# A change to a kernel

A Trainium2 kernel in raw Bass. Each change is traced through the code before it is run; then its result is given, and at the end why.

## The inputs

From the reference program:

~~~python
D_MODEL = 1024
BATCH = 1
SEQ = 1024
DEPTH = 1
DEC_BATCH = 8
DEC_SEQ = 4
PAST_LEN = 8192
PAGE_SIZE = 128
POOL_WIDTH = D_MODEL // 2
POOL_WINDOWS = (2, 4, 8, 16)
N_POOL_GROUPS = len(POOL_WINDOWS)
POOL_GROUP = POOL_WIDTH // N_POOL_GROUPS
POOL_PAD = max(POOL_WINDOWS) - 1
N_HEADS = 8
N_KV_HEADS = 2
HEAD_DIM = 64
GQA_GROUP = N_HEADS // N_KV_HEADS
ATTN_WIDTH = N_HEADS * HEAD_DIM
WINDOW = 128
ATTN_BLOCK = 128
D_FF = 4 * D_MODEL
RMS_EPS = 1e-6
NEG_INF = -1e30
IN_SIZES = (POOL_WIDTH, ATTN_WIDTH, N_KV_HEADS * HEAD_DIM, N_KV_HEADS * HEAD_DIM, D_MODEL, D_MODEL)
IN_SPLITS = tuple(int(s) for s in np.cumsum(IN_SIZES)[:-1])
IN_WIDTH = int(sum(IN_SIZES))
kernel_name = "hybrid_pool_swa_gated_decoder_step"
_drawn_inputs = setup_inputs
def setup_inputs(seed: int = 0) -> dict:
    key = jax.random.key(seed)
    ks = jax.random.split(key, 24)
    f32 = jnp.float32
    nrm = lambda k, shape, s: jax.random.normal(k, shape, f32) * s
    return {
        "x_prompt": nrm(ks[0], (BATCH, SEQ, D_MODEL), 1.0),
        "x_sample": nrm(ks[1], (DEC_BATCH, DEC_SEQ, D_MODEL), 1.0),
        "cache_k": nrm(ks[2], (DEPTH, DEC_BATCH, WINDOW, N_KV_HEADS, HEAD_DIM), 1.0),
        "cache_v": nrm(ks[3], (DEPTH, DEC_BATCH, WINDOW, N_KV_HEADS, HEAD_DIM), 1.0),
        "state_pool": nrm(ks[4], (DEPTH, DEC_BATCH, POOL_PAD, POOL_WIDTH), 1.0),
        "c_prompt": nrm(ks[5], (BATCH, D_MODEL), 1.0),
        "c_sample": nrm(ks[6], (DEC_BATCH, D_MODEL), 1.0),
        "w_ada": nrm(ks[7], (DEPTH, D_MODEL, 6 * D_MODEL), 0.5 * D_MODEL ** -0.5),
        "b_ada": nrm(ks[8], (DEPTH, 6 * D_MODEL), 0.01),
        "norm1_g": 1.0 + nrm(ks[9], (DEPTH, D_MODEL), 0.05),
        "w_in": nrm(ks[10], (DEPTH, D_MODEL, IN_WIDTH), D_MODEL ** -0.5),
        "w_pool": nrm(ks[11], (DEPTH, N_POOL_GROUPS, POOL_GROUP, POOL_GROUP), POOL_GROUP ** -0.5),
        "pool_scale": 1.0 + nrm(ks[12], (DEPTH, POOL_WIDTH), 0.1),
        "attn_sinks": nrm(ks[13], (DEPTH, N_HEADS), 1.0),
        "w_a": nrm(ks[14], (DEPTH, POOL_WIDTH, D_MODEL), POOL_WIDTH ** -0.5),
        "w_b": nrm(ks[15], (DEPTH, ATTN_WIDTH, D_MODEL), ATTN_WIDTH ** -0.5),
        "w_out": nrm(ks[16], (DEPTH, D_MODEL, D_MODEL), D_MODEL ** -0.5),
        "norm2_g": 1.0 + nrm(ks[17], (DEPTH, D_MODEL), 0.05),
        "w_up": nrm(ks[18], (DEPTH, D_MODEL, D_FF), D_MODEL ** -0.5),
        "w_down": nrm(ks[19], (DEPTH, D_FF, D_MODEL), D_FF ** -0.5),
        "final_g": 1.0 + nrm(ks[20], (D_MODEL,), 0.05),
    }
def setup_inputs(seed=0):
    import zlib
    import numpy as np
    out = dict(_drawn_inputs(seed))
    spreads = {}
    factors = {'b_ada': 3.522, 'pool_scale': 3.581, 'attn_sinks': 8.0, 'norm2_g': 2.732}
    for name, (base, spread) in spreads.items():
        noise = np.random.default_rng([zlib.crc32(name.encode()), seed]).standard_normal(out[name].shape)
        drawn = base * np.exp(spread * noise) if base else spread * noise
        out[name] = __import__('jax').numpy.asarray(drawn.astype(out[name].dtype))
    for name, factor in factors.items():
        out[name] = (out[name] * factor).astype(out[name].dtype)
    return out
~~~

## The kernel

This version passes the check below. Parts that the changes do not touch are left out, as marked.

~~~python
import concourse.bass as bass
from concourse import mybir
from contextlib import ExitStack
F32 = mybir.dt.float32
F32R = mybir.dt.float32r
ALU = mybir.AluOpType
ACT = mybir.ActivationFunctionType
AX = mybir.AxisListType
P = 128
D = 1024
DK = D // P
TP = 1024
NB, NT = 8, 4
TS = NB * NT
T = TP + TS
TW = (384, 384, 288)
TC = (0, 384, 768)
TM = max(TW)
BLK = TP // P
HD, NH, NKV = 64, 8, 2
G = NH // NKV
# ... lines 22 to 24 left out
NG = 4
PAD = 15
NMOD = 6 * DK
NC = 1 + NB
CW = 32
SK = NB * WIN + TS
EPS = 1e-6
SCALE = HD ** -0.5
Q0, U0, KZ, VZ = 0, 4, 8, 9
Z_ROW = (KZ, VZ, 0, 1, 2, 3, 4, 5, 6, 7)
N_Z, N_G, N_AB, N_O, N_F = 10, 16, 8, 8, 64
W_Z = 0
W_P = W_Z + N_Z
W_G = W_P + 1
W_AB = W_G + N_G
W_O = W_AB + N_AB
W_F = W_O + N_O
N_W = W_F + N_F
def unit_dmas(u):
    if 2 <= u < 6:
        return 2
    return 3 if W_AB <= u < W_O else 1
def landed(u):
    return 16 * sum(unit_dmas(v) for v in range(u % 2, u + 1, 2))
def wait(eng, sem, value):
    if value > 0:
        eng.wait_ge(sem, value)
class Chain:
    def __init__(self, eng, sem):
        self.eng, self.sem, self.k = eng, sem, 0
    def step(self, ins):
        self.k += 1
        ins.then_inc(self.sem, 1)
        self.eng.wait_ge(self.sem, self.k)
class Banks:
    def __init__(self):
        self.n, self.of = [0] * 8, {}
    def take(self, bank, name):
        n = self.n[bank]
        self.n[bank] += 1
        self.of[name] = (bank, n)
        return n
def hybrid_decoder_step(nc, a, outs):
    y_p, y_s, nk_p, nv_p, npool_p, nk_s, nv_s, npool_s = outs
    ctx = ExitStack()
    with ctx:
        def sem(name):
            return ctx.enter_context(nc.semaphore(name))
# ... lines 73 to 75 left out
        def at(name, offset, shape, dt=F32):
            size = 4
            for s in shape[1:]:
                size *= s
            assert offset % 32 == 0 and offset + size <= arena_bytes, (name, offset, size)
            return nc.alloc_sbuf_tensor_at(name, shape, dt, offset=arena_at + offset)
        ROW = 4 * T
        RA, RB, RC, RD = 0, 8 * ROW, 16 * ROW, 32 * ROW
        RE = RC + 10 * ROW
# ... lines 85 to 98 left out
        mod = small("mod", [P, NMOD, NC])
        vec = small("vec", [P, 68])
        ident = small("ident", [P, P])
        ones = small("ones", [P, P])
        gain1 = small("gain1", [P, DK, NC])
        gain2 = small("gain2", [P, DK, NC])
        pool_s = small("pool_s", [P, NG, NB, PAD + NT])
# ... lines 106 to 136 left out
        h_hi = at("h_hi", RA, [P, DK, T], F32R)
        h_lo = at("h_lo", RB, [P, DK, T], F32R)
# ... lines 139 to 145 left out
        xT = at("xT", RC, [P, DK, T])
# ... lines 147 to 153 left out
        w0_hi = at("w0_hi", RC + 8 * ROW, [P, DK, P], F32R)
        w0_lo = at("w0_lo", RC + 8 * ROW + 4096, [P, DK, P], F32R)
        c_row = at("c_row", RE, [P, D])
# ... lines 157 to 165 stand in the diff
        vc = at("vc", RE + 4096, [P, NB, P])
        bias_s = at("bias_s", RE + 8192, [P, NKV, SK])
        vs_lo = at("vs_lo", RE, [P, NB, P], F32R)
        vs_hi = at("vs_hi", RE + 8192, [P, NB, P], F32R)
        kv_out = at("kv_out", RE + 20480, [P, 512])
        qs_hi = at("qs_hi", RE + 22528, [P, 4, TS], F32R)
        qs_lo = at("qs_lo", RE + 23040, [P, 4, TS], F32R)
        vn_hi = at("vn_hi", RE + 23552, [P, P], F32R)
        vn_lo = at("vn_lo", RE + 24064, [P, P], F32R)
        pr = at("pr", RE, [P, 2, G, 2 * P])
# ... lines 176 to 182 stand in the diff
        pst_hi = at("pst_hi", RD + 17408, [P, 9, P], F32R)
        pst_lo = at("pst_lo", RD + 22016, [P, 9, P], F32R)
        q_hi = at("q_hi", RD, [P, 4, P], F32R)
        q_lo = at("q_lo", RD + 2048, [P, 4, P], F32R)
# ... lines 187 to 205 left out
        psum = ctx.enter_context(nc.psum_tensor("psum", [P, 8, 512], F32))
        gates_d = nc.dram_tensor("gates_scratch", [8, P, 2, T], F32, kind="Internal").ap()
        xT_d = nc.dram_tensor("xT_scratch", [P, DK, T], F32, kind="Internal").ap()
        ready = [sem(f"ready{b}") for b in range(8)]
        free = [sem(f"free{b}") for b in range(8)]
        w_in = [sem("w_in0"), sem("w_in1")]
        w_hi_done, w_lo_done = sem("w_hi_done"), sem("w_lo_done")
        c_in, v_in, s_in, tab_in = sem("c_in"), sem("v_in"), sem("s_in"), sem("tab_in")
        const_done, c_sig, c_silu, pad_done = sem("const_done"), sem("c_sig"), sem("c_silu"), sem("pad_done")
# ... lines 215 to 223 stand in the diff
        kv_copied, ks_hi_done, ks_done, qs_done, vs_done = sem("kv_copied"), sem("ks_hi_done"), sem("ks_done"), sem("qs_done"), sem("vs_done")
        ss_nmax, ss_exp, ss_p, pst_hi_done = sem("ss_nmax"), sem("ss_exp"), sem("ss_p"), sem("pst_hi_done")
        qk_hi_done, qk_lo_done = sem("qk_hi_done"), sem("qk_lo_done")
        nmax_done, exp_done, p_done = sem("nmax_done"), sem("exp_done"), sem("p_done")
        g_saved = [sem("g_saved0"), sem("g_saved1")]
        d_hi_done, d_lo_done = sem("d_hi_done"), sem("d_lo_done")
        s_hi_done, s_lo_done = sem("s_hi_done"), sem("s_lo_done")
# ... lines 231 to 241 left out
        take, turn = banks.take, banks.of
# ... lines 243 to 245 left out
        def weights(u):
# ... lines 247 to 254 left out
            slot = u % 2 if u < W_P else (u - 1) % 2
# ... lines 256 to 264 left out
        def _(pe):
            mm = nc.tensor.matmul
# ... lines 267 to 270 left out
            def tile(name, bank, t, u, xhi, xlo, ks=range(DK)):
                whi, wlo = weights(u)
                wait(pe, free[bank], take(bank, name))
                for k in ks:
# ... lines 275 to 292 stand in the diff
                n = 3 if g < 2 else 2
                last = mm(psum[:, g, 0:n * P], ones[:, :], diag1[:, 3 * g:3 * g + n, :], start=True, stop=True)
                if g == 2:
                    last = mm(psum[:, g, n * P:TW[2]], ones[0:TS, :], diag1[0:TS, BLK, 0:TS], start=True, stop=True)
                last.then_inc(ready[g], 1)
            for b in range(BLK + 1):
                rows = P if b < BLK else TS
                pe.wait_ge(x_land[b], 16)
                for hf in range(2):
                    bank = 4 + 2 * (b % 2) + hf
                    wait(pe, free[bank], take(bank, ("x", b, hf)))
                    for q in range(4):
# ... lines 305 to 344 stand in the diff
                        last = mm3(psum[:, 3 * s + t, 0:TW[t]], weights(s)[0][:, k, :], weights(s)[1][:, k, :], h_hi[:, k, cols(t)], h_lo[:, k, cols(t)], k == 0, k == DK - 1)
# ... lines 346 to 353 stand in the diff
                    if hf == 0:
                        pe.wait_ge(kvc_in, 32)
                    for q in range(4):
                        last = nc.tensor.transpose(psum[:, 3 + hf, q * P:(q + 1) * P], kc[:, 4 * hf + q, :], ident[:, :])
                    last.then_inc(ready[3 + hf], 1)
                wait(pe, free[5], take(5, "kv"))
# ... lines 360 to 370 left out
            def sample_probs(kv):
                pe.wait_ge(ss_p, kv + 1)
                for q, bank in enumerate((4, 5, 3)):
# ... lines 374 to 377 left out
                    last.then_inc(ready[bank], 1)
            def sample_weigh(kv):
                for q in range(3):
                    copied(("st", kv, q))
                pe.wait_ge(vs_done, 1)
                wait(pe, free[6], take(6, ("so", kv)))
                for c in range(NB):
                    mm3(psum[:, 6, 0:P], vs_hi[:, c, :], vs_lo[:, c, :], pst_hi[:, c, :], pst_lo[:, c, :], c == 0, False)
# ... lines 386 to 401 stand in the diff
                        sample_scores(0)
                    if i == 16:
# ... lines 404 to 429 left out
            def turn_probs(i, kv):
                pe.wait_ge(p_done, 2 * i + kv + 1)
                for kk in ([1] if i == 0 else [0, 1]):
                    bank = 3 + 2 * kv + kk
                    wait(pe, free[bank], take(bank, ("pt", i, kv, kk)))
                    for c in range(G):
                        last = nc.tensor.transpose(psum[:, bank, c * P:(c + 1) * P], pr[:, kv, c, kk * P:(kk + 1) * P], ident[:, :])
                    last.then_inc(ready[bank], 1)
# ... lines 438 to 448 left out
            def pool_map(g):
                pe.wait_ge(w_lo_done, W_P + 1)
                pe.wait_ge(d_lo_done, g + 1)
                for t in range(3):
                    wait(pe, free[t], take(t, ("pool", g, t)))
                    mm3(psum[:, t, 0:TW[t]], wp_hi[:, g, :], wp_lo[:, g, :], d_hi[:, cols(t)], d_lo[:, cols(t)], True, True).then_inc(ready[t], 1)
            for i in range(BLK):
                u = W_G + 2 * i
                turn_values(i)
                scores(i)
# ... lines 459 to 474 stand in the diff
                    for g in range(NG):
                        last = nc.tensor.transpose(psum[0:PAD, 3, g * P:(g + 1) * P], pool_last[:, g, :], ident[:, :])
                    last.then_inc(ready[3], 1)
                    wait(pe, free[4], take(4, "pool_tail"))
                    for g in range(NG):
                        last = nc.tensor.transpose(psum[0:NB * PAD, 4, g * P:(g + 1) * P], pool_tail[:, g, :], ident[:, :])
                    last.then_inc(ready[4], 1)
# ... lines 482 to 577 left out
                    tile(("last", t, j), j % 3, t, W_F + f, ff_hi, ff_lo)
# ... lines 579 to 584 left out
        def _(act):
            fn = nc.scalar.activation
            def there(name):
                bank, n = turn[name]
                act.wait_ge(ready[bank], n + 1)
                return free[bank]
# ... lines 591 to 593 left out
            def split_hi(u):
                act.wait_ge(w_in[u % 2], landed(u))
                if held_before(u) is not None:
                    there(last_of[held_before(u)])
                fn(weights(u)[0][:, 0:(NG if u == W_P else DK), :], w_raw[u % 2][:, 0:(NG if u == W_P else DK), :], ACT.Copy).then_inc(w_hi_done, 1)
            act.dma_start(c_row[0:1, :], a["c_prompt"]).then_inc(c_in, 16)
            act.dma_start(c_row[1:NC, :], a["c_sample"]).then_inc(c_in, 16)
            for r0, n, name in ((0, NMOD, "b_ada"), (NMOD, DK, "norm1_g"), (NMOD + DK, DK, "norm2_g"), (NMOD + 2 * DK, NG, "pool_scale")):
                act.dma_start(v_row[r0:r0 + n, :], a[name].rearrange("o (j p) -> (o j) p", p=P)).then_inc(v_in, 16)
            act.dma_start(s_row[0:NB * PAD, :], a["state_pool"][0].rearrange("b r c -> (b r) c")).then_inc(s_in, 16)
            act.dma_start(sink_p[:, :], a["attn_sinks"][0].partition_broadcast(P)).then_inc(tab_in, 16)
            for g in range(G):
                act.dma_start(sink_s[g * TS:(g + 1) * TS, :], a["attn_sinks"][0].rearrange("(v g) -> g v", g=G)[g].partition_broadcast(TS), allow_slow_non_contiguous=True).then_inc(tab_in, 16)
# ... lines 607 to 618 stand in the diff
                    done = there(("x", b, hf))
                    fn(xT[:, 4 * hf:4 * hf + 4, b * P:b * P + n], psum[:, 4 + 2 * (b % 2) + hf, :].rearrange("p (j c) -> p j c", c=P)[:, :, 0:n], ACT.Copy).then_inc(done, 1)
# ... lines 621 to 647 stand in the diff
                fn(z[:, Z_ROW[u], cols(t)], psum[:, turn["z", u, t][0], 0:TW[t]], ACT.Copy).then_inc(done, 1)
            for u in range(2):
# ... lines 650 to 656 stand in the diff
                fn(ps[:, kv, :], ps[:, kv, :], ACT.Exp, bias=nmx[:, kv, 0:1], accum_out=rsum[:, kv, 0:1])
# ... lines 658 to 671 stand in the diff
                        fn(ks_hi[:, 0:NB * WIN].rearrange("p (b k) -> p b k", b=2), psum[:, 3:5, :], ACT.Copy).then_inc(ks_hi_done, 1)
                        fn(ks_hi[:, NB * WIN:SK], z[:, KZ, TP:T], ACT.Copy).then_inc(ks_hi_done, 1)
                        done = there("kv")
                        fn(kv_out[:, 0:256], psum[:, 5, 0:256], ACT.Copy).then_inc(kv_copied, 1)
                        fn(kv_out[0:TS, 256:512], psum[0:TS, 5, 256:512], ACT.Copy).then_inc(done, 1)
# ... lines 677 to 693 left out
            def gate_copy(i, which, t):
                done = there(("g", W_G + 2 * i + which, t))
                wait(act, g_saved[which], 16 * i)
                fn(g_out[:, which, cols(t)], psum[:, t, 0:TW[t]], ACT.Copy).then_inc(done, 1)
# ... lines 698 to 703 left out
            def pt_copy(i, kv):
                kk0 = 1 if i == 0 else 0
                if i:
                    there(("o", i - 1))
                for kk in range(kk0, 2):
                    done = there(("pt", i, kv, kk))
                    fn(pT[:, kv, kk, :], psum[:, 3 + 2 * kv + kk, :], ACT.Copy).then_inc(done, 1)
            for i in range(BLK):
                u = W_G + 2 * i
                split_hi(u + 1)
                done = there(("v", i))
                fn(v_tok[:, i % 2, :], psum[:, 7, 0:P], ACT.Copy).then_inc(done, 1)
                exps(i, 0)
# ... lines 717 to 731 stand in the diff
                        fn(z[:, U0 + i - 1, cols(t)], psum[:, t, 0:TW[t]], ACT.Identity, scale=vec[:, NMOD + 2 * DK + i - 1:NMOD + 2 * DK + i]).then_inc(done, 1)
                if i < 4:
# ... lines 734 to 739 stand in the diff
                    done = there("pool_tail")
                    fn(pools_out[0:NB * PAD, :], psum[0:NB * PAD, 4, :], ACT.Copy).then_inc(done, 1)
            def gate_sig(j):
                act.wait_ge(g_back[j % 2], 16 * (j // 2 + 1))
                fn(g_in[:, j % 2, :, :], g_in[:, j % 2, :, :], ACT.Sigmoid).then_inc(sig_done, 1)
# ... lines 745 to 747 left out
            for k in range(4):
                fn(a_hi[:, k, :], z[:, U0 + k, :], ACT.Copy).then_inc(s_hi_done, 1)
            freed(("o", BLK - 1))
            for k in range(4):
# ... lines 752 to 758 stand in the diff
                    split_hi(W_AB + j + 1)
# ... lines 760 to 767 stand in the diff
                fn(h2_hi[:, j, TC[t]:TC[t] + n], nrm2[:, j % 2, 0:n], ACT.Identity, bias=mod[:, 3 * DK + j, 0:1]).then_inc(n2_hi, 1)
            def r2_copy(t):
                done = there(("R2", t))
                fn(R[:, cols(t)], psum[:, 7, 0:TW[t]], ACT.Copy).then_inc(done, 1)
# ... lines 772 to 836 left out
        def _(dve):
            tt, ts_, stt = nc.vector.tensor_tensor, nc.vector.tensor_scalar, nc.vector.scalar_tensor_tensor
            ch = Chain(dve, dve_c)
            def f(t):
                return t.bitcast(F32)
            def there(name):
                bank, n = turn[name]
                dve.wait_ge(ready[bank], n + 1)
                return free[bank]
# ... lines 846 to 874 left out
            dve.wait_ge(const_done, 4)
            for b in range(9):
# ... lines 877 to 879 left out
                if b in (4, 7):
                    dve.wait_ge(rms_done, b // 3)
# ... lines 882 to 897 stand in the diff
                dve.wait_ge(n_hi, j + 1)
                stt(h_lo[:, j, 0:TP], nrm[:, j % 2, :], mod[:, j, 0:1], f(h_hi[:, j, 0:TP]), ALU.add, ALU.subtract).then_inc(h_done, 1)
            for hf in range(2):
                freed(("x", 7, hf))
# ... lines 902 to 915 stand in the diff
                u = z[:, U0 + g, :]
                for t in range(3):
                    freed(("z", 6 + g, t))
                us = u[:, TP:T].rearrange("p (b t) -> p b t", t=NT)
                ch.step(nc.vector.tensor_copy(pool_last[:, g, :], u[:, TP - PAD:TP]))
                ch.step(nc.vector.tensor_copy(pool_s[:, g, :, PAD:PAD + NT], us))
                cur, cur_s, lag = u[:, 0:TP], pool_s[:, g, :, :], 1
                bufs, bufs_s = [win_a, win_b], [win_sa, win_sb]
                while lag < w:
                    new, new_s = bufs[0][:, :], bufs_s[0][:, :, :]
                    bufs.reverse()
                    bufs_s.reverse()
                    tt(new[:, lag:TP], cur[:, lag:TP], cur[:, 0:TP - lag], ALU.add)
                    nc.vector.tensor_copy(new[:, 0:lag], cur[:, 0:lag])
                    ch.step(tt(new_s[:, :, 2 * lag - 1:], cur_s[:, :, 2 * lag - 1:], cur_s[:, :, lag - 1:PAD + NT - lag], ALU.add))
                    cur, cur_s, lag = new, new_s, 2 * lag
                ch.step(tt(cur[:, 0:16], cur[:, 0:16], inv_cnt[:, g, :], ALU.mult))
                tt(u[:, 0:16], cur[:, 0:16], u[:, 0:16], ALU.subtract)
                stt(u[:, 16:TP], cur[:, 16:TP], 1.0 / w, u[:, 16:TP], ALU.mult, ALU.subtract)
                stt(us, cur_s[:, :, PAD:PAD + NT], 1.0 / w, us, ALU.mult, ALU.subtract).then_inc(pool_done, 1)
                dve.wait_ge(pool_done, g + 1)
# ... lines 937 to 947 left out
            def sample_norm(kv):
# ... lines 949 to 951 left out
                ts_(ps[:, kv, :], ps[:, kv, :], rden[:, kv, 0:1], None, ALU.mult).then_inc(ss_p, 1)
            def sample_probs_lo(kv):
# ... lines 954 to 957 left out
                tt(pst_lo[0:TS, NB, :], psum[0:TS, 3, 0:P], f(pst_hi[0:TS, NB, :]), ALU.subtract).then_inc(done3, 1)
            dve.wait_ge(tab_in, 16 * 6)
# ... lines 960 to 968 stand in the diff
                            done = free[turn["kc", hf][0]]
                            tt(ks_lo[:, 512 * hf:512 * hf + 512], psum[:, 3 + hf, :], f(ks_hi[:, 512 * hf:512 * hf + 512]), ALU.subtract).then_inc(done, 1)
                        tt(ks_lo[:, NB * WIN:SK], z[:, KZ, TP:T], f(ks_hi[:, NB * WIN:SK]), ALU.subtract).then_inc(ks_done, 1)
                        dve.wait_ge(bs_in, 16)
# ... lines 973 to 1013 left out
            for i in range(BLK):
# ... lines 1015 to 1017 left out
                split_lo(u + 1)
                soft_b(i, 0)
# ... lines 1020 to 1031 stand in the diff
                dve.wait_ge(s_hi_done, k + 1)
                src, hi, lo = (z[:, U0 + k, :], a_hi[:, k, :], a_lo[:, k, :]) if k < 4 else (z[:, Q0 + k - 4, :], o_hi[:, k - 4, :], o_lo[:, k - 4, :])
                tt(lo, src, f(hi), ALU.subtract).then_inc(s_lo_done, 1)
# ... lines 1035 to 1049 left out
            def add_gated(name, j, t, gate_chunk, res):
# ... lines 1051 to 1053 left out
                c0 = TC[t]
# ... lines 1055 to 1160 left out
        def _(pool):
            tt = nc.gpsimd.tensor_tensor
            cp = nc.gpsimd.tensor_copy
            ch = Chain(pool, pool_c)
            def f(t):
                return t.bitcast(F32)
            def there(name):
                bank, n = turn[name]
                pool.wait_ge(ready[bank], n + 1)
            def freed(name):
                bank, n = turn[name]
                pool.wait_ge(free[bank], n + 1)
            ch.step(nc.gpsimd.memset(ident[:, :], 0.0))
            nc.gpsimd.affine_select(out=ident[:, :], in_=ident[:, :], compare_op=ALU.not_equal, fill=1.0, base=0, pattern=[[-1, P]],
                                    channel_multiplier=1).then_inc(const_done, 1)
            nc.gpsimd.memset(c_pad[:, :, :], 0.0).then_inc(const_done, 1)
# ... lines 1177 to 1185 stand in the diff
                if g == 2:
                    last = tt(ssq[0:TS, BLK:BLK + 1], rms[0:TS, BLK:BLK + 1], half[0:TS, 0:1], ALU.pow)
# ... lines 1188 to 1191 left out
            def norm_samples(src, gain, dst_hi, dst_lo, shift, j0, j1, done):
                def v(t):
                    return t.rearrange("p j (b t) -> p j b t", t=NT)
                j, n = slice(j0, j1), j1 - j0
                smp, flat = smp_t[:, j, :, :], smp_t[:, j, :, :].rearrange("p j b t -> p j (b t)")
                ch.step(tt(smp, v(src[:, j, TP:T]), gain[:, j, 1:NC].unsqueeze(3).to_broadcast([P, n, NB, NT]), ALU.mult))
                ch.step(tt(flat, flat, R[:, TP:T].unsqueeze(1).to_broadcast([P, n, TS]), ALU.mult))
                ch.step(tt(smp, smp, mod[:, shift + j0:shift + j1, 1:NC].unsqueeze(3).to_broadcast([P, n, NB, NT]), ALU.add))
                ch.step(cp(dst_hi[:, j, TP:T], flat))
                tt(dst_lo[:, j, TP:T], flat, f(dst_hi[:, j, TP:T]), ALU.subtract).then_inc(done, 1)
# ... lines 1202 to 1210 stand in the diff
            freed("kv")
            ch.step(cp(vn_hi[0:TS, :], kv_out[0:TS, 3 * P:4 * P]))
# ... lines 1213 to 1215 left out
            pool.wait_ge(kvc_in, 32)
            ch.step(cp(vs_hi[:, :, :], vc[:, :, :]))
            tt(vs_lo[:, :, :], vc[:, :, :], f(vs_hi[:, :, :]), ALU.subtract).then_inc(vs_done, 1)
# ... lines 1219 to 1248 left out
        def _(sp):
            def there(name):
                bank, n = turn[name]
                sp.wait_ge(ready[bank], n + 1)
# ... lines 1253 to 1260 left out
            def load_unit(u):
# ... lines 1262 to 1282 left out
                else:
                    g, j = (u - W_F) // 16, (u - W_F) % 16
                    if j < 8:
                        whole(u, a["w_up"][0][:, (8 * g + j) * P:(8 * g + j + 1) * P])
                    else:
# ... lines 1288 to 1327 stand in the diff
            freed("kv")
            sp.dma_start(nk_p[0, 0].rearrange("w h d -> w (h d)"), kv_out[:, 0:P]).then_inc(sent_kv, 16)
            sp.dma_start(nv_p[0, 0].rearrange("w h d -> w (h d)"), kv_out[:, P:2 * P]).then_inc(sent_kv, 16)
            for new, c in ((nk_s, 2 * P), (nv_s, 3 * P)):
                for b in range(NB):
                    sp.dma_start(new[0, b, WIN - NT:WIN].rearrange("w h d -> w (h d)"), kv_out[b * NT:(b + 1) * NT, c:c + P]).then_inc(sent_kv, 16)
# ... lines 1334 to 1396 left out
def _shape_tables(np):
# ... lines 1398 to 1401 left out
    row = np.arange(P)
# ... lines 1403 to 1429 left out
~~~

## The check

Each version is built for the chip and then run in the instruction-level simulator with its race detector on. The run must end, and the outputs must be finite and agree with the reference within bounds. A version can fail by a data race, a semaphore race, a deadlock, NaN or inf, wrong values, a read of memory that it has not written, or a refusal by the build. The simulator fills memory that was never written with NaN and refuses most reads of bytes that still belong to an earlier tile.

## Change 1, to the kernel above

~~~diff
--- before.py
+++ after.py
@@ -157,9 +157,8 @@
         c_sil = at("c_sil", RE + 4096, [P, D])
         nrm = at("nrm", RE, [P, 2, TP])
         diag1 = at("diag1", RE + 12288, [P, 9, P])
-        ada_row = at("ada_row", RE + 16896, [P, 2, 2 * P])
+        ada_row = at("ada_row", RE + 16896, [P, 2, P])
         c_pad = at("c_pad", RE + 18944, [P, DK, CW])
-        fold = at("fold", RE + 19968, [P, NC])
         v_row = at("v_row", RE + 20480, [P, P])
         s_row = at("s_row", RE + 20992, [P, PW])
         kc = at("kc", RE, [P, NB, P])
@@ -176,7 +175,7 @@
         pT = at("pT", RE + 8192, [P, NKV, 2, G * P])
         d_hi = at("d_hi", RE + 16384, [P, T], F32R)
         d_lo = at("d_lo", RE + 20608, [P, T], F32R)
-        ada_p = [at(f"ada_p{s}", RD + 1024 + 8192 * s, [P, DK, 2 * P]) for s in range(4)]
+        ada_p = [at(f"ada_p{s}", RD + 1024 + 16384 * s, [P, DK, 4 * P]) for s in range(2)]
         ks_hi = at("ks_hi", RD, [P, SK], F32R)
         ks_lo = at("ks_lo", RD + 4224, [P, SK], F32R)
         ps = at("ps", RD + 8448, [P, 2, SK])
@@ -215,9 +214,9 @@
         x_land = [sem(f"x_land{b}") for b in range(9)]
         x_sq, xt_saved = sem("x_sq"), sem("xt_saved")
         ms_done, rms_done, diag_done = sem("ms_done"), sem("rms_done"), sem("diag_done")
-        ada_in = [sem(f"ada_in{s}") for s in range(4)]
+        ada_in = [sem(f"ada_in{s}") for s in range(2)]
         ada_rest = [sem(f"ada_rest{s}") for s in range(2)]
-        fold_done, gain_done = sem("fold_done"), sem("gain_done")
+        gain_done = sem("gain_done")
         n_tmp, n_hi, h_done, hs_done = sem("n_tmp"), sem("n_hi"), sem("h_done"), sem("hs_done")
         kvc_in, bs_in, bp_in, sent, sent_kv = sem("kvc_in"), sem("bs_in"), sem("bp_in"), sem("sent"), sem("sent_kv")
         pool_done, tail_done = sem("pool_done"), sem("tail_done")
@@ -275,18 +274,19 @@
                     last = mm3(psum[:, bank, 0:TW[t]], whi[:, k, :], wlo[:, k, :], xhi[:, k - ks[0], cols(t)], xlo[:, k - ks[0], cols(t)], k == ks[0], k == ks[-1])
                 last.then_inc(ready[bank], 1)
                 last_of[u] = name
+            def turn_vectors():
+                pe.wait_ge(c_silu, 1)
+                take(3, "cv")
+                for j in range(DK):
+                    nc.tensor.transpose(psum[:, 3, 16 * j:16 * j + NC], c_sil[0:NC, j * P:(j + 1) * P], ident[0:NC, 0:NC])
+                pe.wait_ge(v_in, 64)
+                nc.tensor.transpose(psum[:, 3, P:P + 68], v_row[0:68, :], ident[0:68, 0:68]).then_inc(ready[3], 1)
+                pe.wait_ge(s_in, 16)
+                take(2, "state")
+                for g in range(NG):
+                    last = nc.tensor.transpose(psum[:, 2, 120 * g:120 * g + 120], s_row[0:120, g * P:(g + 1) * P], ident[0:120, 0:120])
+                last.then_inc(ready[2], 1)
             pe.wait_ge(const_done, 4)
-            pe.wait_ge(c_silu, 1)
-            take(3, "cv")
-            for j in range(DK):
-                nc.tensor.transpose(psum[:, 3, 16 * j:16 * j + NC], c_sil[0:NC, j * P:(j + 1) * P], ident[0:NC, 0:NC])
-            pe.wait_ge(v_in, 64)
-            nc.tensor.transpose(psum[:, 3, P:P + 68], v_row[0:68, :], ident[0:68, 0:68]).then_inc(ready[3], 1)
-            pe.wait_ge(s_in, 16)
-            take(2, "state")
-            for g in range(NG):
-                last = nc.tensor.transpose(psum[:, 2, 120 * g:120 * g + 120], s_row[0:120, g * P:(g + 1) * P], ident[0:120, 0:120])
-            last.then_inc(ready[2], 1)
             def spread(g):
                 wait(pe, free[g], take(g, ("R", g)))
                 pe.wait_ge(diag_done, g + 1)
@@ -305,40 +305,41 @@
                         j = 4 * hf + q
                         last = nc.tensor.transpose(psum[:, bank, q * P:q * P + rows], x_in[b][0:rows, j * P:(j + 1) * P], ident[0:rows, 0:rows])
                     last.then_inc(ready[bank], 1)
+                if b == 4:
+                    turn_vectors()
                 if b in (5, 8):
                     spread(b // 3 - 1)
-            def ada_rows(name, slot, bank):
-                wait(pe, free[bank], take(bank, name))
+            def ada_rows(name, slot):
+                wait(pe, free[6], take(6, name))
                 for k in range(DK):
-                    q = k % 4
-                    last = mm(psum[CW * q:CW * q + CW, bank, 0:2 * P], c_pad[:, k, :], ada_p[slot][:, k, :], start=k < 4, stop=k >= 4)
-                last.then_inc(ready[bank], 1)
+                    for q in range(4):
+                        last = mm(psum[CW * q:CW * q + CW, 6, 0:P], c_pad[:, k, :], ada_p[slot][:, k, q * P:(q + 1) * P], start=k == 0, stop=k == DK - 1)
+                last.then_inc(ready[6], 1)
             def copied(name):
                 b, n = turn[name]
                 pe.wait_ge(free[b], n + 1)
-            def ada_fold(name, s, row, bank):
-                copied(row)
-                wait(pe, free[bank], take(bank, name))
-                for q in range(2):
-                    last = mm(psum[:, bank, 16 * q:16 * q + NC], ada_row[:, s, q * P:(q + 1) * P], fold[:, :], start=True, stop=True)
-                last.then_inc(ready[bank], 1)
+            def ada_turn(name, s, rows):
+                copied(rows)
+                wait(pe, free[7], take(7, name))
+                nc.tensor.transpose(psum[:, 7, 0:P], ada_row[:, s, :], ident[:, :]).then_inc(ready[7], 1)
+            def pair_rows(p):
+                pe.wait_ge(ada_in[p % 2], 32 * (p // 2 + 1))
+                ada_rows(("row", p), p % 2)
+            def pair_turn(p):
+                ada_turn(("turned", p), p % 2, ("row", p))
             pe.wait_ge(pad_done, 1)
-            for j in range(2):
-                pe.wait_ge(ada_in[j], 32)
-                ada_rows(("row", j), j, 6)
-                if j == 0:
-                    spread(2)
-                    pe.wait_ge(fold_done, 1)
-                ada_fold(("fold", j), j, ("row", j), 7)
-            pe.wait_ge(w_lo_done, 2)
+            pair_rows(0)
+            spread(2)
+            pair_turn(0)
             for k in range(DK):
-                if k + 2 < DK:
-                    j = k + 2
-                    pe.wait_ge(ada_in[j % 4], 32 * (j // 4 + 1))
-                    ada_rows(("row", j), j % 4, 6)
-                pe.wait_ge(h_done, k + 1)
-                pe.wait_ge(hs_done, k + 1)
+                if k in (1, 2, 4):
+                    pair_rows(k // 2 + 1)
                 for s in range(2):
+                    if k == 0:
+                        pe.wait_ge(w_lo_done, s + 1)
+                    if s == 0:
+                        pe.wait_ge(h_done, k + 1)
+                        pe.wait_ge(hs_done, k // 2 + 1)
                     for t in range(3):
                         if k == 0:
                             wait(pe, free[3 * s + t], take(3 * s + t, ("z", s, t)))
@@ -346,8 +347,8 @@
                         if k == DK - 1:
                             last.then_inc(ready[3 * s + t], 1)
                     last_of[s] = ("z", s, 2)
-                    if s == 0 and k + 2 < DK:
-                        ada_fold(("fold", k + 2), k % 2, ("row", k + 2), 7)
+                    if s == 0 and k in (1, 2, 4):
+                        pair_turn(k // 2 + 1)
             def sample_turns():
                 for hf in range(2):
                     wait(pe, free[3 + hf], take(3 + hf, ("kc", hf)))
@@ -386,16 +387,16 @@
                 mm3(psum[:, 6, 0:P], vn_hi[0:TS, :], vn_lo[0:TS, :], pst_hi[0:TS, NB, :], pst_lo[0:TS, NB, :], False, True).then_inc(ready[6], 1)
             def rest_rows(n):
                 pe.wait_ge(ada_rest[n % 2], 16 * (n // 2 + 1))
-                ada_rows(("rest", n), 2 + n % 2, 6)
-            def rest_fold(n):
-                ada_fold(("rfold", n), n % 2, ("rest", n), 7)
+                ada_rows(("rest", n), n % 2)
+            def rest_turn(n):
+                ada_turn(("rturned", n), n % 2, ("rest", n))
             for u in range(2, N_Z):
                 for t in range(3):
                     i = 3 * (u - 2) + t
-                    if 3 <= i < 19:
-                        rest_fold(i - 3)
-                    if 2 <= i < 18:
-                        rest_rows(i - 2)
+                    if i % 2 and 3 <= i < 19:
+                        rest_turn((i - 3) // 2)
+                    if i % 2 == 0 and 2 <= i < 18:
+                        rest_rows((i - 2) // 2)
                     if i == 12:
                         sample_turns()
                     if i == 14:
@@ -459,16 +460,16 @@
                 pe.wait_ge(w_lo_done, u + 1)
                 tile(("g", u, 0), 0, 0, u, h_hi, h_lo)
                 tile(("g", u, 1), 1, 1, u, h_hi, h_lo)
+                tile(("g", u, 2), 2, 2, u, h_hi, h_lo)
                 turn_probs(i, 0)
-                tile(("g", u, 2), 2, 2, u, h_hi, h_lo)
-                turn_probs(i, 1)
+                if 1 <= i < 5:
+                    pool_map(i - 1)
                 pe.wait_ge(w_lo_done, u + 2)
                 tile(("g", u + 1, 0), 0, 0, u + 1, h_hi, h_lo)
+                turn_probs(i, 1)
+                tile(("g", u + 1, 1), 1, 1, u + 1, h_hi, h_lo)
                 weigh(i)
-                tile(("g", u + 1, 1), 1, 1, u + 1, h_hi, h_lo)
                 tile(("g", u + 1, 2), 2, 2, u + 1, h_hi, h_lo)
-                if 1 <= i < 5:
-                    pool_map(i - 1)
                 if i == 5:
                     pe.wait_ge(tail_done, 1)
                     wait(pe, free[3], take(3, "pool_last"))
@@ -607,12 +608,13 @@
             act.dma_start(inv_cnt[:, :, :].rearrange("p g c -> p (g c)"), a["inv_count"].partition_broadcast(P)).then_inc(tab_in, 16)
             act.wait_ge(c_in, 32)
             fn(c_sil[0:NC, :], c_row[0:NC, :], ACT.Sigmoid).then_inc(c_sig, 1)
-            act.wait_ge(const_done, 4)
-            cv_free = there("cv")
-            fn(c_pad[:, :, 0:NC], psum[:, 3, 0:P].rearrange("p (j c) -> p j c", c=16)[:, :, 0:NC], ACT.Copy).then_inc(pad_done, 1)
-            fn(vec[:, :], psum[:, 3, P:P + 68], ACT.Copy).then_inc(cv_free, 1)
-            state_free = there("state")
-            fn(pool_s[:, :, :, 0:PAD], psum[:, 2, 0:480].rearrange("p (g b r) -> p g b r", g=NG, b=NB), ACT.Copy).then_inc(state_free, 1)
+            def vector_copies():
+                act.wait_ge(const_done, 4)
+                cv_free = there("cv")
+                fn(c_pad[:, :, 0:NC], psum[:, 3, 0:P].rearrange("p (j c) -> p j c", c=16)[:, :, 0:NC], ACT.Copy).then_inc(pad_done, 1)
+                fn(vec[:, :], psum[:, 3, P:P + 68], ACT.Copy).then_inc(cv_free, 1)
+                state_free = there("state")
+                fn(pool_s[:, :, :, 0:PAD], psum[:, 2, 0:480].rearrange("p (g b r) -> p g b r", g=NG, b=NB), ACT.Copy).then_inc(state_free, 1)
             def x_copy(b):
                 n = P if b < BLK else TS
                 for hf in range(2):
@@ -621,27 +623,30 @@
             def r_copy(g):
                 done = there(("R", g))
                 fn(R[:, cols(g)], psum[:, g, 0:TW[g]], ACT.Copy).then_inc(done, 1)
-            def row_copy(name, s, n):
+            def row_copy(name, s, before):
                 done = there(name)
-                if n >= 2:
-                    there(("fold", n - 2) if n < DK + 2 else ("rfold", n - 2 - DK))
-                fn(ada_row[:, s, :], psum[:, turn[name][0], 0:2 * P], ACT.Copy).then_inc(done, 1)
+                if before:
+                    there(before)
+                fn(ada_row[:, s, :], psum[:, 6, 0:P], ACT.Copy).then_inc(done, 1)
             for b in range(6):
                 x_copy(b)
+                if b == 4:
+                    vector_copies()
             r_copy(0)
             for b in range(6, 9):
                 x_copy(b)
             r_copy(1)
-            row_copy(("row", 0), 0, 0)
+            row_copy(("row", 0), 0, None)
             r_copy(2)
-            row_copy(("row", 1), 1, 1)
             split_hi(0)
-            split_hi(1)
             for k in range(DK):
+                if k in (2, 3, 5):
+                    p = (k + 1) // 2 if k > 2 else 1
+                    row_copy(("row", p), p % 2, ("turned", p - 2) if p >= 2 else None)
                 act.wait_ge(n_tmp, k + 1)
                 fn(h_hi[:, k, 0:TP], nrm[:, k % 2, :], ACT.Identity, bias=mod[:, k, 0:1]).then_inc(n_hi, 1)
-                if k + 2 < DK:
-                    row_copy(("row", k + 2), k % 2, k + 2)
+                if k == 0:
+                    split_hi(1)
             split_hi(2)
             def z_copy(u, t):
                 done = there(("z", u, t))
@@ -650,7 +655,7 @@
                 for t in range(3):
                     z_copy(u, t)
             act.wait_ge(xt_saved, 16)
-            act.wait_ge(hs_done, DK)
+            act.wait_ge(hs_done, DK // 2)
             act.wait_ge(h_done, DK)
             def sample_exp(kv):
                 act.wait_ge(ss_nmax, kv + 1)
@@ -658,14 +663,15 @@
                 fn(esk[:, kv, 0:1], dsk[:, kv, 0:1], ACT.Exp).then_inc(ss_exp, 1)
             for u in range(2, N_Z):
                 if u + 1 == W_P:
-                    there(("rest", 15))
+                    there(("rest", 7))
                 split_hi(u + 1)
                 if u == N_Z - 1:
                     split_hi(W_G)
                 for t in range(3):
                     i = 3 * (u - 2) + t
-                    if 2 <= i < 18:
-                        row_copy(("rest", i - 2), i % 2, DK + i - 2)
+                    if i % 2 == 0 and 2 <= i < 18:
+                        n = (i - 2) // 2
+                        row_copy(("rest", n), n % 2, ("rturned", n - 2) if n >= 2 else ("turned", 2 + n))
                     if i == 12:
                         there(("kc", 0))
                         there(("kc", 1))
@@ -717,15 +723,8 @@
                 gate_copy(i, 0, 0)
                 exps(i, 1)
                 gate_copy(i, 0, 1)
+                gate_copy(i, 0, 2)
                 pt_copy(i, 0)
-                gate_copy(i, 0, 2)
-                pt_copy(i, 1)
-                split_hi(u + 2)
-                gate_copy(i, 1, 0)
-                done = there(("o", i))
-                fn(z[:, Q0:Q0 + G, i * P:(i + 1) * P], psum[:, 7, :].rearrange("p (c t) -> p c t", c=G), ACT.Copy).then_inc(done, 1)
-                gate_copy(i, 1, 1)
-                gate_copy(i, 1, 2)
                 if 1 <= i < 5:
                     for t in range(3):
                         done = there(("pool", i - 1, t))
@@ -734,6 +733,13 @@
                     act.wait_ge(pool_done, i + 1)
                     act.wait_ge(sent_kv, 16 * 18)
                     fn(d_hi[:, :], z[:, U0 + i, :], ACT.Copy).then_inc(d_hi_done, 1)
+                split_hi(u + 2)
+                gate_copy(i, 1, 0)
+                pt_copy(i, 1)
+                gate_copy(i, 1, 1)
+                done = there(("o", i))
+                fn(z[:, Q0:Q0 + G, i * P:(i + 1) * P], psum[:, 7, :].rearrange("p (c t) -> p c t", c=G), ACT.Copy).then_inc(done, 1)
+                gate_copy(i, 1, 2)
                 if i == 5:
                     done = there("pool_last")
                     fn(poolp_out[0:PAD, :], psum[0:PAD, 3, :], ACT.Copy).then_inc(done, 1)
@@ -752,7 +758,6 @@
                 fn(o_hi[:, k, :], z[:, Q0 + k, :], ACT.Copy).then_inc(s_hi_done, 1)
             split_hi(W_AB + 1)
             gate_sig(0)
-            gate_sig(1)
             act.wait_ge(s_lo_done, 8)
             for j in range(N_AB):
                 if j:
@@ -760,8 +765,8 @@
                 for t in range(3):
                     act.wait_ge(sum_done, 3 * j + t + 1)
                     fn(mg_hi[:, j, cols(t)], mt[:, 0, t, 0:TW[t]], ACT.Copy).then_inc(mg_hi_done, 1)
-                if j + 2 < N_AB:
-                    gate_sig(j + 2)
+                if j + 1 < N_AB:
+                    gate_sig(j + 1)
             def h2_high(t, j):
                 n = min(TW[t], TP - TC[t])
                 act.wait_ge(n2_tmp, 8 * t + j + 1)
@@ -882,16 +887,22 @@
                     diagonal(b // 3 - 1, diag1, 3 * (b // 3 - 1), diag_done)
             dve.wait_ge(rms_done, 3)
             diagonal(2, diag1, 6, diag_done)
-            def ada_add(name, c0, dc):
-                done = there(name)
-                bank, n = turn[name]
-                tt(mod[:, c0:c0 + dc + 1:dc, :], psum[:, bank, 0:32].rearrange("p (s c) -> p s c", c=16)[:, :, 0:NC],
-                   vec[:, c0:c0 + dc + 1:dc].unsqueeze(2).to_broadcast([P, 2, NC]), ALU.add).then_inc(done, 1)
-                dve.wait_ge(done, n + 1)
+            def pair_add(p):
+                done = there(("turned", p))
+                by_kind, add = mod[:, :, :].rearrange("p (a j) c -> p a j c", j=DK), vec[:, 0:NMOD].rearrange("p (a j) -> p a j", j=DK)
+                js = slice(2 * p, 2 * p + 2)
+                tt(by_kind[:, 0:2, js, :], psum[:, 7, 0:P].rearrange("p (a j c) -> p a j c", a=2, j=2)[:, :, :, 0:NC],
+                   add[:, 0:2, js].unsqueeze(3).to_broadcast([P, 2, 2, NC]), ALU.add).then_inc(done, 1)
+                dve.wait_ge(done, turn["turned", p][1] + 1)
+                stt(gain1[:, js, :], mod[:, DK + 2 * p:DK + 2 * p + 2, :], 1.0, vec[:, NMOD + 2 * p:NMOD + 2 * p + 2].unsqueeze(2).to_broadcast([P, 2, NC]), ALU.add, ALU.mult)\
+                    .then_inc(gain_done, 1)
+                dve.wait_ge(gain_done, p + 1)
+            def rest_add(n):
+                done = there(("rturned", n))
+                c = slice(2 * DK + 4 * n, 2 * DK + 4 * n + 4)
+                tt(mod[:, c, :], psum[:, 7, 0:P].rearrange("p (q c) -> p q c", q=4)[:, :, 0:NC], vec[:, c].unsqueeze(2).to_broadcast([P, 4, NC]), ALU.add).then_inc(done, 1)
+                dve.wait_ge(done, turn["rturned", n][1] + 1)
             def norm(j):
-                ada_add(("fold", j), j, DK)
-                stt(gain1[:, j, :], mod[:, DK + j, :], 1.0, vec[:, NMOD + j:NMOD + j + 1].to_broadcast([P, NC]), ALU.add, ALU.mult).then_inc(gain_done, 1)
-                dve.wait_ge(gain_done, j + 1)
                 wait(dve, h_done, j - 1)
                 stt(nrm[:, j % 2, :], xT[:, j, 0:TP], gain1[:, j, 0:1], R[:, 0:TP], ALU.mult, ALU.mult).then_inc(n_tmp, 1)
             def norm_lo(j):
@@ -902,14 +913,19 @@
                 freed(("x", 8, hf))
             for g in range(3):
                 freed(("R", g))
+            pair_add(0)
             norm(0)
             split_lo(0)
+            norm_lo(0)
             split_lo(1)
             norm(1)
-            for j in range(DK):
-                norm_lo(j)
-                if j + 2 < DK:
-                    norm(j + 2)
+            norm_lo(1)
+            for p in range(1, DK // 2):
+                pair_add(p)
+                norm(2 * p)
+                norm(2 * p + 1)
+                norm_lo(2 * p)
+                norm_lo(2 * p + 1)
             split_lo(2)
             def pool_group(g):
                 w = 2 << g
@@ -960,9 +976,8 @@
             for u in range(2, N_Z):
                 for t in range(3):
                     i = 3 * (u - 2) + t
-                    if 3 <= i < 19:
-                        n = i - 3
-                        ada_add(("rfold", n), 2 * DK + 2 * n, 1)
+                    if i % 2 and 3 <= i < 19:
+                        rest_add((i - 3) // 2)
                     if i == 12:
                         dve.wait_ge(ks_hi_done, 2)
                         for hf in range(2):
@@ -1020,12 +1035,12 @@
                 soft_b(i, 1)
                 if i + 1 < BLK:
                     qk_low(i + 1)
+                if i < 3:
+                    pool_group(i + 1)
                 split_lo(u + 2)
                 if i < 4:
                     dve.wait_ge(d_hi_done, i + 1)
                     tt(d_lo[:, :], z[:, U0 + i, :], f(d_hi[:, :]), ALU.subtract).then_inc(d_lo_done, 1)
-                if i < 3:
-                    pool_group(i + 1)
                 if i == 2:
                     nc.vector.tensor_copy(pool_tail[:, :, :].rearrange("p g (b r) -> p g b r", b=NB), pool_s[:, :, :, NT:PAD + NT]).then_inc(tail_done, 1)
             for k in range(8):
@@ -1177,9 +1192,6 @@
             nc.gpsimd.memset(ones[:, :], 1.0).then_inc(const_done, 1)
             nc.gpsimd.memset(half[:, :], -0.5).then_inc(const_done, 1)
             pool.wait_ge(const_done, 4)
-            ch.step(tt(fold[:, :], ident[:, 0:NC], ident[:, CW:CW + NC], ALU.add))
-            ch.step(tt(fold[:, :], fold[:, :], ident[:, 2 * CW:2 * CW + NC], ALU.add))
-            tt(fold[:, :], fold[:, :], ident[:, 3 * CW:3 * CW + NC], ALU.add).then_inc(fold_done, 1)
             def powers(g, done):
                 n = 3 if g < 2 else 2
                 last = tt(ssq[:, 3 * g:3 * g + n], rms[:, 3 * g:3 * g + n], half[:, 0:n], ALU.pow)
@@ -1202,9 +1214,9 @@
             freed(("R", 2))
             for hf in range(2):
                 freed(("x", 8, hf))
-            for j in range(DK):
-                pool.wait_ge(gain_done, j + 1)
-                norm_samples(xT, gain1, h_hi, h_lo, 0, j, j + 1, hs_done)
+            for p in range(DK // 2):
+                pool.wait_ge(gain_done, p + 1)
+                norm_samples(xT, gain1, h_hi, h_lo, 0, 2 * p, 2 * p + 2, hs_done)
             freed(("z", 5, 2))
             ch.step(cp(qs_hi[:, :, :], z[:, Q0:Q0 + G, TP:T]))
             tt(qs_lo[:, :, :], z[:, Q0:Q0 + G, TP:T], f(qs_hi[:, :, :]), ALU.subtract).then_inc(qs_done, 1)
@@ -1288,40 +1300,46 @@
                         whole(u, a["w_down"][0][g * D:(g + 1) * D, (j - 8) * P:(j - 7) * P])
             def ada_cols(c):
                 return a["w_ada"][0][:, c].rearrange("(k p) c -> p k c", p=P)
-            def load_ada(j):
-                if j >= 4:
-                    there(("row", j - 4))
-                sp.dma_start(ada_p[j % 4][:, :, 0:P], ada_cols(slice(j * P, (j + 1) * P))).then_inc(ada_in[j % 4], 16)
-                sp.dma_start(ada_p[j % 4][:, :, P:2 * P], ada_cols(slice(D + j * P, D + (j + 1) * P))).then_inc(ada_in[j % 4], 16)
+            def load_pair(p):
+                if p >= 2:
+                    there(("row", p - 2))
+                for kind in range(2):
+                    sp.dma_start(ada_p[p % 2][:, :, kind * 2 * P:(kind + 1) * 2 * P], ada_cols(slice(kind * D + 2 * p * P, kind * D + (2 * p + 2) * P))).then_inc(ada_in[p % 2], 16)
             def load_rest(n):
-                there(("row", 6 + n) if n < 2 else ("rest", n - 2))
-                sp.dma_start(ada_p[2 + n % 2][:, :, :], ada_cols(slice(2 * D + 2 * n * P, 2 * D + (2 * n + 2) * P))).then_inc(ada_rest[n % 2], 16)
+                there(("row", 2 + n) if n < 2 else ("rest", n - 2))
+                sp.dma_start(ada_p[n % 2][:, :, :], ada_cols(slice(2 * D + 4 * n * P, 2 * D + (4 * n + 4) * P))).then_inc(ada_rest[n % 2], 16)
             for b in range(9):
                 src = a["x_prompt"][0, b * P:(b + 1) * P, :] if b < BLK else a["x_sample"].rearrange("b t d -> (b t) d")
                 sp.dma_start(x_in[b][0:(P if b < BLK else TS), :], src).then_inc(x_land[b], 16)
-            load_ada(0)
-            load_ada(1)
+            load_pair(0)
             load_unit(0)
             load_unit(1)
-            for j in range(2, DK):
-                load_ada(j)
+            for p in range(1, 4):
+                load_pair(p)
             load_unit(2)
             for hf in range(2):
                 freed(("x", 7, hf))
                 freed(("x", 8, hf))
+            load_unit(3)
             sp.dma_start(xT_d, xT[:, :, :]).then_inc(xt_saved, 16)
-            load_unit(3)
             load_rest(0)
+            load_unit(4)
             load_rest(1)
-            for u in range(4, N_Z):
-                for n in range(max(2, 3 * (u - 4)), min(3 * (u - 4) + 3, 16)):
-                    load_rest(n)
-                if u == 6:
+            load_unit(5)
+            for n in range(2, 8):
+                if n == 3:
+                    load_unit(6)
+                if n == 4:
+                    load_unit(7)
+                if n == 5:
                     sp.wait_ge(h_done, DK)
                     sp.dma_start(kc[:, :, :], a["cache_k"][0].rearrange("b w h d -> w b (h d)")).then_inc(kvc_in, 16)
                     sp.dma_start(vc[:, :, :], a["cache_v"][0].rearrange("b w h d -> w b (h d)")).then_inc(kvc_in, 16)
                     sp.dma_start(bias_s[:, :, :], a["alibi_sample"]).then_inc(bs_in, 16)
-                load_unit(u)
+                if n == 6:
+                    load_unit(8)
+                load_rest(n)
+            load_unit(9)
             for cache, new in ((a["cache_k"], nk_s), (a["cache_v"], nv_s)):
                 sp.dma_start(new[0, :, 0:WIN - NT].rearrange("b w h d -> b w (h d)"),
                              cache[0, :, NT:WIN].rearrange("b w h d -> b w (h d)")).then_inc(sent, 16)
~~~

### Trace

1. The hunks in order.
   - Allocations: `ada_row` shrinks to [P,2,P] and `fold` goes. `ada_p` becomes two slots of [P,8,512] at RD+1024+16384*s.
   - Semaphores: `ada_in` has 2, and `fold_done` goes.
   - PE start: `turn_vectors` (banks 3 and 2) moves after x block 4.
   - PE ada: `ada_rows` puts four column blocks in four quadrants of bank 6, `ada_turn` transposes into bank 7, and pairs run at k = 1, 2, 4.
   - PE rest: 8 units, rows at even i, turns at odd i.
   - PE turns: `pool_map`, `turn_probs` and `weigh` are reordered.
   - ACT: `vector_copies`, `row_copy`, `hs_done` at DK//2, gate/pt/pool order, one `gate_sig` ahead.
   - DVE: `pair_add`, `rest_add`, norm order, `pool_group` before `split_lo`.
   - Pool: no fold, and sample norms by pairs.
   - SP: `load_pair`, new `load_rest` slots, new load order.

2. Sizes. ROW is 4*1056 = 4224. A slot is 8*512*4 = 16384 B, so slot 0 is RD+1024..RD+17408 and slot 1 is RD+17408..RD+33792. The old four slots covered the same total. `ada_row` is 1024 B, ending at RE+17920, below `c_pad` at RE+18944. The total does not grow. What else lives under the slots is taken up in step 8.

3. Do the four interleaved groups in bank 6 destroy each other's accumulation? Group q writes partitions 32q..32q+31, `start=k == 0`. The Trainium skill's PSUM page says the first-matmul clear covers the bank only on the quadrants written, and that groups in different quadrants are independent. `c_pad` supplies 32 columns with zero padding, so all 128 partitions of bank 6 hold defined values before the [P,P] copy and transpose.

4. Is the layout read correctly? After the transpose, column 32q+c is block q, condition c. For pair 0, `load_pair` fills columns 0..255 with shift chunks 0,1 and 256..511 with scale chunks 8,9. `pair_add` views 128 as a=2, j=2, c=32 and writes mod kinds 0 and 1, js 0:2. For pair 3, js is 6:8, giving mod 6,7 and 14,15. `rest_add(7)` writes 16+28..47, and its DMA ends at column 2048+4096 = 6144. Shapes [P,2,2,9] and [P,4,9] agree with the operands, and at most one input is in PSUM.

5. Can the pair pipeline hang? PE issues rows 1 before k=1. ACT copies them at its k=2, before waiting `n_tmp` 3, and needs only `n_tmp` 2 before that. DVE supplies 2 by `pair_add(0)`, norm(0), norm(1). PE's turn 1 follows s=0 of k=1, needing `h_done` 2 (norm_lo(1)) and `hs_done` 1. Rows 2 are issued at k=2, and ACT copies at k=3 with p=(3+1)//2=2. Turn 2 needs `h_done` 3, reached by norm(2), norm(3), norm_lo(2). Rows 3 are issued at k=4, ACT copies at k=5 with p=3, and `h_done` 5 comes from norm_lo(4). Each wait has an earlier source, ending with `hs_done` 4 = DK//2 on ACT.

6. Are `ada_row` halves and `ada_p` reloads protected? Row p≥2 waits ("turned", p-2), rest n<2 waits ("turned", 2+n), and later ones ("rturned", n-2). `load_pair(2)` waits `there(("row", 0))`, and `load_rest(0)` waits ("row", 2). Among the ada users themselves the slots are closed by these lines.

7. Moved vectors. `turn_vectors` keeps the waits on `c_silu`, `v_in` and `s_in`, and precedes spread(0), which takes bank 0. `vector_copies` supplies `vec` before bank 6 rows and DVE `pair_add`. Banks 2 and 3 get their frees from the same copies, so the bank counts advance as before.

8. Who else uses slot 0 while rest units use it? The old `ada_rows(("rest", n), 2 + n % 2, 6)` put rest data only at RD+17408 and above, leaving RD+1024..17408 idle after row 5. The new line is `ada_rows(("rest", n), n % 2)`, so even n uses RD+1024..17408. The unchanged line `ks_hi = at("ks_hi", RD, [P, SK], F32R)` covers RD..RD+4224, `ks_lo` RD+4224..8448 and `ps` RD+8448..16896. All three overlap slot 0.

9. When are those written? ACT at i=12 does `row_copy(("rest", 5), ...)`, waits `there(("kc", 0))` and `there(("kc", 1))`, and then writes `ks_hi[:, 0:NB * WIN]`, bytes RD..RD+4096. DVE follows with `ks_lo`.

10. When is slot 0 last used? Rest units 0,2,4,6 use it. PE's `rest_rows((i - 2) // 2)` gives unit 4 at i=10 and unit 6 at i=14. SP's `load_rest(6)` waits only for ("rest", 4) ready, after `load_unit(8)`, and then its DMA writes RD+1024..17408 and increments `ada_rest[0]` to 64. So unit 6's DMA is in flight or landed around i=11..13, and PE reads it at i=14, two steps after the ACT write at i=12.

11. Could a wait order them? ACT's last waits before `ks_hi` are ready[6] for rest 5, ready[7] for rest turn 3, and ready[3], ready[4] for `sample_turns`. PE issued all of those by i=12, before `rest_rows(6)`; none implies `ada_rest[0]` ≥ 64. In the other direction, `load_rest(6)` does not wait for `ks_hi_done`, nor does `rest_rows(6)`: it waits `ada_rest[0]` 64 and free[6], which ACT's rest 5 copy gave before the `ks_hi` write. The unit-8 load's hidden wait can concern its raw weight slot, but it cannot make ACT wait for the later rest 6 DMA. Even if it held that load back behind the ACT write, the DMA would then overwrite `ks_hi`, with PE's score reads following. The Trainium skill's DMA page gives the completion semaphore as the only order for a landed transfer, and ACT never waits on this one. The bytes RD+1024..RD+4096 therefore have a DMA write and a PE read unordered with an ACT write.

12. Slot 1 is similar in shape: rest 7 reads it at i=16, and `pst_hi` sits at RD+17408. The lines writing `pst_hi` are left out, so nothing is concluded there.

13. Remaining turns. PE order is g2, pt0, pool, g'0, pt1, g'1, weigh, g'2, and ACT copies in that same order. `pool_map(i-1)` needs `d_lo_done` i, given by DVE in turn i-1. ACT's `pool_done` i+1 comes from `pool_group(i)`, in DVE's turn i-1 for i of 1 to 3 and before DVE's turns for i=0. No cycle appears. The `gate_sig` lookahead drops to one and only delays work.

14. Weighing. The early pair pipeline, layouts and turns hold. The first fault met is at i=12: the `ks_hi` write into live slot 0 against rest unit 6. It exists on every schedule, since the missing order is structural. Its numeric effect (corrupt modulation or keys) would appear only later. The race detector is expected to report the unordered accesses first.

Verdict before the run: it fails with a data race (chance of passing: 3 in 100).

### Result

The version failed with a data race.

~~~text
RaceCondition: Single-core race (core 0)
WRITE(ks_hi_154) without proper synchronization with prior op WRITE(ada_p0_152) that updates ada_rest0 to 64, but this WRITE only waited on ada_rest0 >= 48. The prior op is SDMA packets on HWDGE queue of SP (qSPDynamicHW) engines 0,1,2,3,4,5,6,7,8,9,10,11,12,13,14,15 (#40 on engine 0).
Prior Instruction I-13908 :  SP DMACopy wait:S[ready6]>=13 out=[dt.float32@ada_p0_152_set:[[4096, 128], [512, 8], [1, 512]]] in=[dt.float32@in_w_ada_dram_set+5120:[[6144, 128], [786432, 8], [1, 512]]] queue=qSPDynamicHW mode=Copy oob_is_err=True cce_op=AluOpType.bypass single_packet=False ant_dge_precooked=True  update:S[ada_rest0]+=16
Current Instruction I-9853 : ACT Activation wait:S[ready4]>=7 out=[dt.float32r@ks_hi_154_set:[[1056, 128], [1, 1024]]] in=[dt.float32@psum_set+1536:[[4096, 128], [1, 1024]], 0, 1, 0] func=ActivationFunctionType.Copy  update:S[ks_hi_done]++1
~~~

## Trying a fix

Step 8 found the overlap and steps 9 to 11 the missing order. `ada_p0` is slot 0; `ada_rest0` to 64 is the landing of `load_rest(6)`, as the current write to `ks_hi` follows only 48, the landing of rest 4. All slot 0 rest reads must precede i=12.

~~~diff
--- before.py
+++ after.py
@@ -394,8 +394,8 @@
                 for t in range(3):
                     i = 3 * (u - 2) + t
-                    if i % 2 and 3 <= i < 19:
-                        rest_turn((i - 3) // 2)
-                    if i % 2 == 0 and 2 <= i < 18:
-                        rest_rows((i - 2) // 2)
+                    if 3 <= i < 11:
+                        rest_turn(i - 3)
+                    if 2 <= i < 10:
+                        rest_rows(i - 2)
                     if i == 12:
                         sample_turns()
@@ -670,6 +670,6 @@
                 for t in range(3):
                     i = 3 * (u - 2) + t
-                    if i % 2 == 0 and 2 <= i < 18:
-                        n = (i - 2) // 2
+                    if 2 <= i < 10:
+                        n = i - 2
                         row_copy(("rest", n), n % 2, ("rturned", n - 2) if n >= 2 else ("turned", 2 + n))
                     if i == 12:
@@ -977,6 +977,6 @@
                 for t in range(3):
                     i = 3 * (u - 2) + t
-                    if i % 2 and 3 <= i < 19:
-                        rest_add((i - 3) // 2)
+                    if 3 <= i < 11:
+                        rest_add(i - 3)
                     if i == 12:
                         dve.wait_ge(ks_hi_done, 2)
@@ -1328,8 +1328,4 @@
             load_unit(5)
             for n in range(2, 8):
-                if n == 3:
-                    load_unit(6)
-                if n == 4:
-                    load_unit(7)
                 if n == 5:
                     sp.wait_ge(h_done, DK)
@@ -1337,8 +1333,7 @@
                     sp.dma_start(vc[:, :, :], a["cache_v"][0].rearrange("b w h d -> w b (h d)")).then_inc(kvc_in, 16)
                     sp.dma_start(bias_s[:, :, :], a["alibi_sample"]).then_inc(bs_in, 16)
-                if n == 6:
-                    load_unit(8)
                 load_rest(n)
-            load_unit(9)
+            for u in range(6, N_Z):
+                load_unit(u)
             for cache, new in ((a["cache_k"], nk_s), (a["cache_v"], nv_s)):
                 sp.dma_start(new[0, :, 0:WIN - NT].rearrange("b w h d -> b w (h d)"),
~~~

Rest rows now run at i=2 to 9, turns at 3 to 10, so the `ready[3]` and `ready[4]` waits at i=12 follow PE's wait for `ada_rest0` 64. The denser rows could deadlock if SP loaded unit 8 first; all rest loads therefore precede units 6 to 9, while rest 7 likely needs no unit above 5. The bank order is unchanged. Hidden allocations and the reordered later turns remain the main risk. Chance of passing: 80 in 100.

The patched version passed the check.

The pass confirms that rest reads finished before i=12 order `ks_hi` behind unit 6's load; the patched version was not run on a chip. It cures the fault and gives up the two-step spacing of the rest units and the loads of units 6 to 8 among them. "All slot 0 rest reads must precede i=12" is too strong: writing `ks_hi` after unit 6's read at i=14 could also serve. That rest 7 needs no unit above 5 holds for its load, which waits for ("rest", 5) at i=7, and for PE's rows at i=9. ACT's copy at i=9 stands behind `split_hi(u + 1)` with u = 5, and so behind the landing of unit 6, which SP loads right after rest 7. That the bank order is unchanged rests in part on left-out lines: the calls of `sample_weigh`, which takes bank 6, are not printed.

## Why change 1 failed

The deciding rule: where an engine writes bytes that a DMA loads and another engine reads, waits (or a barrier), direct or through other engines, must put the new write after the load and its last reader, or the load after the new write and its last reader. The Trainium skill's DMA page makes the full completion count the proof that data has landed. Before the change, `2 + n % 2` kept rest data at RD+17408 and above, clear of the keys.

A chip could be harmed: if the load lands first, the keys can overwrite unit 6's weights before PE reads them; if later, it overwrites the keys before the sample scores.

The trace in hindsight. The forecast was right, and steps 8 to 11 decided it. Step 10's "in flight or landed around i=11..13" is an estimate, and step 11's remark on the unit-8 load touches left-out lines; neither carries the verdict.

Step 12 left slot 1 against `pst_hi` open. In the patched version PE reads unit 7 there at i=9 instead of i=16, and the pass shows no race, while the lines writing `pst_hi` remain left out.

To carry over. When a change moves loads into other slots of an aliased arena, list every buffer on the new slots' bytes and check that its writes and reads are ordered against the loads and reads of the slot, whichever come first, and not only that the users of the same ring are ordered among themselves.
